# A change to a kernel

A Trainium2 kernel in Tile. Each change is traced through the code before it is run; then its result is given, and at the end why.

## The inputs

From the reference program:

~~~python
D_MODEL = 1024
BATCH = 1
SEQ = 1024
DEPTH = 2
HEAD_DIM = 64
D_ATTN = D_MODEL // 2
ATTN_HEADS = D_ATTN // HEAD_DIM
Q_BLOCK = 128
D_CONV = D_MODEL // 4
CONV_K = 3
D_POOL = D_MODEL // 4
POOL_WINDOWS = (2, 4, 8, 16)
POOL_GROUPS = len(POOL_WINDOWS)
POOL_GROUP_DIM = D_POOL // POOL_GROUPS
POOL_OUT_DIM = D_MODEL // POOL_GROUPS
N_BRANCHES = 3
D_FF = -(-8 * D_MODEL // (3 * 256)) * 256
EPS = 1e-6
IN_SIZES = (D_ATTN, D_ATTN, D_ATTN, ATTN_HEADS, D_CONV, D_CONV, D_CONV, D_POOL, N_BRANCHES * D_MODEL)
D_IN = sum(IN_SIZES)
IN_SPLITS = tuple(int(v) for v in np.cumsum(IN_SIZES)[:-1])
kernel_name = "fox_conv_pool_gated_hybrid"
_drawn_inputs = setup_inputs
def setup_inputs(seed: int = 0) -> dict:
    key = jax.random.key(seed)
    ks = jax.random.split(key, 16)
    nrm = lambda k, shape, fan_in: jax.random.normal(k, shape, jnp.float32) * (fan_in ** -0.5)
    return {
        "x": jax.random.normal(ks[0], (BATCH, SEQ, D_MODEL), jnp.float32),
        "norm_mix_g": 1.0 + 0.02 * jax.random.normal(ks[1], (DEPTH, D_MODEL), jnp.float32),
        "w_in": nrm(ks[2], (DEPTH, D_MODEL, D_IN), D_MODEL),
        "forget_b": jax.random.uniform(ks[3], (DEPTH, ATTN_HEADS), jnp.float32, 2.0, 5.0),
        "q_norm_g": 1.0 + 0.02 * jax.random.normal(ks[4], (DEPTH, HEAD_DIM), jnp.float32),
        "k_norm_g": 1.0 + 0.02 * jax.random.normal(ks[5], (DEPTH, HEAD_DIM), jnp.float32),
        "w_attn_out": nrm(ks[6], (DEPTH, D_ATTN, D_MODEL), D_ATTN),
        "conv_w": nrm(ks[7], (DEPTH, CONV_K, D_CONV), CONV_K),
        "w_conv_out": nrm(ks[8], (DEPTH, D_CONV, D_MODEL), D_CONV),
        "pool_w": nrm(ks[9], (DEPTH, POOL_GROUPS, POOL_GROUP_DIM, POOL_OUT_DIM), POOL_GROUP_DIM),
        "pool_scale": 1.0 + 0.1 * jax.random.normal(ks[10], (DEPTH, D_MODEL), jnp.float32),
        "w_o": nrm(ks[11], (DEPTH, D_MODEL, D_MODEL), D_MODEL),
        "norm_ffn_g": 1.0 + 0.02 * jax.random.normal(ks[12], (DEPTH, D_MODEL), jnp.float32),
        "w_ffn_in": nrm(ks[13], (DEPTH, D_MODEL, 2 * D_FF), D_MODEL),
        "w_ffn_out": nrm(ks[14], (DEPTH, D_FF, D_MODEL), D_FF),
    }
def setup_inputs(seed=0):
    import zlib
    import numpy as np
    out = dict(_drawn_inputs(seed))
    spreads = {}
    factors = {'q_norm_g': 8.0, 'k_norm_g': 8.0, 'norm_ffn_g': 3.173}
    for name, (base, spread) in spreads.items():
        noise = np.random.default_rng([zlib.crc32(name.encode()), seed]).standard_normal(out[name].shape)
        drawn = base * np.exp(spread * noise) if base else spread * noise
        out[name] = __import__('jax').numpy.asarray(drawn.astype(out[name].dtype))
    for name, factor in factors.items():
        out[name] = (out[name] * factor).astype(out[name].dtype)
    return out
~~~

## The kernel

This version passes the check below. Parts that the changes do not touch are left out, as marked.

~~~python
from collections import deque
from contextlib import ExitStack
import concourse.bass as bass
import concourse.tile as tile
from concourse import mybir
from concourse._compat import with_exitstack
from concourse.masks import make_identity
F32 = mybir.dt.float32
F32R = mybir.dt.float32r
AF = mybir.ActivationFunctionType
ALU = mybir.AluOpType
PSUM = bass.MemoryType.PSUM
DRAM = bass.MemoryType.DRAM
P = 128
S = 1024
D = 1024
KT = D // P
NH = 2
HN = S // NH
L = 2
HEADS = 8
HD = 64
PAIRS = HEADS // 2
DIN = 5640
OFF_Q, OFF_K, OFF_V, OFF_F = 0, 512, 1024, 1536
OFF_CX, OFF_CB, OFF_CC, OFF_PX, OFF_G = 1544, 1800, 2056, 2312, 2568
DFF = 2816
FB = DFF // P
EPS = 1e-6
NEG = -1.0e30
GROUPS = [(0, 2), (2, 5), (7, 5), (12, 5), (17, 5)]
OUT_COLS = {2: 4, 4: 2, 5: 1}
LOOK = 2
FINE = 4
QDEF = 5
# ... lines 36 to 41 stand in the diff
        self.fine = fine
        self.run = run
@with_exitstack
def trunk_kernel(ctx: ExitStack, tc: tile.TileContext, x, norm_mix_g, w_in, forget_b, q_norm_g, k_norm_g,
                 w_attn_out, conv_w, w_conv_out, pool_w, pool_scale, w_o, norm_ffn_g, w_ffn_in, w_ffn_out, out):
    nc = tc.nc
    V, A, G, T = nc.vector, nc.scalar, nc.gpsimd, nc.tensor
    const = ctx.enter_context(tc.tile_pool(name="const", bufs=1))
    dr = ctx.enter_context(tc.tile_pool(name="dr", bufs=1, space=DRAM))
    ps = ctx.enter_context(tc.tile_pool(name="ps", bufs=1, space=PSUM))
    idf = const.tile([P, P], F32, name="idf")
    make_identity(nc, idf)
    idr = const.tile([P, P], F32R, name="idr")
    V.tensor_copy(out=idr, in_=idf)
    cst = ExitStack()
    sp_ = cst.enter_context(tc.tile_pool(name="cst", bufs=1))
    stage = sp_.tile([P, P], F32, name="stage")
    maskr = const.tile([P, P], F32R, name="maskr")
    G.memset(stage, 0.0)
    G.affine_select(out=stage, in_=stage, pattern=[[-1, P]], compare_op=ALU.is_ge, fill=NEG, base=0,
                    channel_multiplier=1)
    V.tensor_copy(out=maskr, in_=stage)
    stage1 = sp_.tile([P, P], F32, name="stage1")
    G.memset(stage1, 1.0)
    ones = const.tile([P, P], F32R, name="ones")
    V.tensor_copy(out=ones, in_=stage1)
    stage2 = sp_.tile([P, P], F32, name="stage2")
    G.memset(stage2, 0.0)
    G.memset(stage2[0:64, 0:64], 1.0)
    G.memset(stage2[64:128, 64:128], 1.0)
    bones = const.tile([P, P], F32R, name="bones")
    V.tensor_copy(out=bones, in_=stage2)
    eps8 = const.tile([P, 1], F32, name="eps8")
    G.memset(eps8, EPS * D / P)
    def columns(src, n, name):
        t = const.tile([P, L, n], F32, name=name)
        nc.sync.dma_start(out=t, in_=src.rearrange("l (k p) -> p l k", p=P))
        return t
    gm = const.tile([P, L, KT], F32, name="gm")
    gf = const.tile([P, L, KT], F32, name="gf")
    psc = const.tile([P, L, KT], F32, name="psc")
    cw = const.tile([P, L, 3, 2], F32, name="cw")
# ... lines 84 to 108 stand in the diff
    xs = {}
    def xspill(m, n, src):
        t = dr.tile([P, HN], F32, tag=f"xs{m}{n}", name=f"xs{m}{n}")
        nc.sync.dma_start(out=t, in_=src)
        xs[m, n] = t
    plan = deque()
    loaded = deque()
    def load(spec, pool=None, tag="w", size=1024):
        pool, bufs = (wp, 3) if pool is None else (pool, 1)
        src, shape = spec[0:2]
        copies = spec[2] if len(spec) > 2 else 1
        cnt = shape[0] * shape[1]
        raw = wp.tile([P, 1024], F32, tag="wr", name="wr", bufs=2)
        rv = raw[:, 0:cnt]
        step_ = P // copies
        for c in range(copies):
# ... lines 125 to 134 stand in the diff
        rv = raw[:, 0:KT * HEADS].rearrange("p (a b) -> p a b", b=HEADS)
        nc.sync.dma_start(out=rv, in_=src)
# ... lines 137 to 144 stand in the diff
        for u in plan:
            if u in loaded_w:
                continue
            if pending and pending + len(u.specs) > LOOK:
                break
            loaded_w[u] = [load_f(s) if s[1] == "f" else load(s) for s in u.specs]
            pending += len(u.specs)
    loaded_w = {}
    current = [None]
    def step():
        while True:
            if current[0] is None:
                if not plan:
                    return False
                u = plan[0]
                if u not in loaded_w:
                    prefetch()
                w = loaded_w.pop(u)
# ... lines 163 to 172 left out
    def defer(fn, steps=3):
        later.append([steps, fn])
# ... lines 175 to 180 left out
    def drain():
        while step():
            pass
        while later:
            run_later(True)
    def wspec(src, rows, c0, cols):
        return (src[rows[0]:rows[1], c0:c0 + cols].rearrange("(k p) m -> p k m", p=P), ((rows[1] - rows[0]) // P, cols))
    wide_tags = ["d0", "d1", "d2", "pv", "qk", "pt", "qk", "pt"]
    dense_tags = [wide_tags]
    dense_at = [0]
    def dbank():
        tags = dense_tags[0]
        t = tags[dense_at[0] % len(tags)]
        dense_at[0] += 1
        return ps.tile([P, HN], F32, tag=t, name="dps", bufs=2 if t in ("qk", "pt") else 1)
    def mm3(dst, ws, rs, start=True, stop=True):
        n = len(ws)
        for k in range(n):
            (wh, wl), (rh, rl) = ws[k], rs[k]
            T.matmul(dst, lhsT=wh, rhs=rh, start=start and k == 0, stop=False)
            T.matmul(dst, lhsT=wh, rhs=rl, start=False, stop=False)
            T.matmul(dst, lhsT=wl, rhs=rh, start=False, stop=stop and k == n - 1)
# ... lines 203 to 214 stand in the diff
        return ys
    h = {}
    acc = {}
    def square_acc(pool, m, n, src):
        if m == 0:
            acc[n] = pool.tile([P, HN], F32, tag=f"acc{n}", name=f"acc{n}")
            A.activation(out=acc[n], in_=src, func=AF.Square)
        else:
            t = pool.tile([P, HN], F32, tag="sq", name="sq", bufs=2)
            A.activation(out=t, in_=src, func=AF.Square)
            (G if m < 6 else V).tensor_tensor(out=acc[n], in0=acc[n], in1=t, op=ALU.add)
# ... lines 226 to 232 stand in the diff
        T.matmul(pss, lhsT=ones, rhs=sh, start=True, stop=False)
# ... lines 234 to 240 stand in the diff
            hh = hp.tile([P, HN], F32R, tag=f"hh{k}{n}", name=f"hh{k}{n}")
            hl = hp.tile([P, HN], F32R, tag=f"hl{k}{n}", name=f"hl{k}{n}")
            hilo(hh, hl, hf, G if k % 2 else V)
            h[k, n] = (hh, hl)
            if spill:
                xspill(k, n, xt[k, n])
    def rhs_h(n):
        return [h[k, n] for k in range(KT)]
    def proj_unit(spec, evac, order=None):
        def run(w):
            wh, wl = w[0]
            for n in range(NH):
                b = dbank()
                rh = rhs_h(n)
                kf = KT // FINE
                for f in range(FINE):
                    mm3(b, [(wh[:, k, :], wl[:, k, :]) for k in range(f * kf, (f + 1) * kf)], rh[f * kf:(f + 1) * kf],
# ... lines 258 to 263 left out
    def merged_units(units):
        def run(w):
            gens, at = [], 0
            for u in units:
                gens.append(u.run(w[at:at + len(u.specs)]))
                at += len(u.specs)
            for n in range(NH):
                for u, g in zip(units, gens):
                    for _ in range(u.fine):
                        next(g)
                        yield
        return Unit([s for u in units for s in u.specs], run)
    stack = ExitStack()
    xp = stack.enter_context(tc.tile_pool(name="xp", bufs=1))
    def xtile(m, n):
        return xp.tile([P, HN], F32, tag=f"x{m}{n}", name=f"x{m}{n}")
    def first_weights(l):
        wn = w_in[l]
        u = Unit([wspec(wn, (0, D), c, P) for c in (OFF_Q, OFF_K)]
# ... lines 283 to 326 stand in the diff
        stack = ExitStack()
        ap = stack.enter_context(tc.tile_pool(name=f"ap{l}", bufs=1))
        dense_tags[0] = ["d0", "d1", "pv", "qk", "pt", "qk", "pt"]
        dense_at[0] = 0
        win = w_in[l]
        adr = {}
        tgate, spilled = {}, set()
        negc_dram = dr.tile([HEADS, S], F32, tag="negc", name="negc")
        sp = ap.tile([P, 2, HN], F32, tag="at", name="sp").rearrange("p a b -> p (a b)")[0:HEADS]
        def f_evac(n, b):
            cols = slice(n * HN, (n + 1) * HN)
            z = ap.tile([HEADS, HN], F32, tag="t0", name="z", bufs=2)
            e = ap.tile([HEADS, HN], F32, tag="t1", name="e")
            u = ap.tile([HEADS, HN], F32, tag="t2", name="u")
            ln = ap.tile([HEADS, HN], F32, tag="t3", name="ln")
# ... lines 342 to 350 stand in the diff
            V.tensor_tensor(out=z, in0=z, in1=ln, op=ALU.add)
            V.tensor_tensor_scan(out=sp[:, cols], data0=z, data1=z,
                                 initial=0.0 if n == 0 else sp[:, n * HN - 1:n * HN], op0=ALU.add, op1=ALU.bypass)
            G.dma_start(out=negc_dram[:, cols], in_=sp[:, cols])
        def f_run(w):
            hv, _ = w[0]
            for n in range(NH):
                b = dbank()
                for k in range(KT):
                    T.matmul(b, lhsT=hv[:, k, :], rhs=h[k, n][0], start=k == 0, stop=False)
                    T.matmul(b, lhsT=hv[:, k, :], rhs=h[k, n][1], start=False, stop=k == KT - 1)
                f_evac(n, b)
                yield
        f_unit = Unit([(win[:, OFF_F:OFF_F + HEADS].rearrange("(k p) m -> p k m", p=P), "f")], f_run)
# ... lines 365 to 381 stand in the diff
                else:
                    sq = ap.tile([P, HN], F32, tag="t1", name="qsq")
# ... lines 384 to 393 stand in the diff
                    waiting.append(job)
                else:
                    jobs = [waiting.pop(), job]
                    defer(lambda: scale_qk(jobs), Q0DEF)
            return evac
# ... lines 399 to 405 stand in the diff
                if y is None:
                    y = ap.tile([P, HN], F32, tag="t2", name="ry")
                    t = ap.tile([P, HN], F32, tag="t1", name="rt")
# ... lines 409 to 415 stand in the diff
            cols = slice(n * HN, (n + 1) * HN)
            gcol = (gqs if which == "q" else gk)[:, l:l + 1]
            V.scalar_tensor_tensor(out=qf, in0=qf, scalar=gcol, in1=r, op0=ALU.mult, op1=ALU.mult)
            lo, hi = slice(0, HD), slice(HD, P)
            if which == "q":
                qa = ap.tile([P, HN], F32R, tag="qa", name="qa", bufs=3)
                qb = ap.tile([P, HN], F32R, tag="qb", name="qb", bufs=3)
                A.copy(out=qa[lo], in_=qf[lo])
                A.copy(out=qb[hi], in_=qf[hi])
                V.tensor_tensor(out=qa[hi], in0=qf[lo], in1=qa[lo].bitcast(F32), op=ALU.subtract)
                V.tensor_tensor(out=qb[lo], in0=qf[hi], in1=qb[hi].bitcast(F32), op=ALU.subtract)
                d["qa", n], d["qb", n] = qa, qb
            else:
                A.copy(out=d["ka"][lo, cols], in_=qf[lo])
                A.copy(out=d["kb"][hi, cols], in_=qf[hi])
                A.copy(out=d["ka"][hi, cols], in_=qf[lo])
                A.copy(out=d["kb"][lo, cols], in_=qf[hi])
                V.tensor_tensor(out=d["kl"][lo, cols], in0=qf[lo], in1=d["ka"][lo, cols].bitcast(F32),
                                op=ALU.subtract)
                V.tensor_tensor(out=d["kl"][hi, cols], in0=qf[hi], in1=d["kb"][hi, cols].bitcast(F32),
                                op=ALU.subtract)
        def v_evac(p):
            def evac(n, b):
                vf = ap.tile([P, HN], F32, tag="t0", name="vf", bufs=2)
                A.copy(out=vf, in_=b)
                defer(lambda: turn_v(p, n, vf), VDEF)
            return evac
        def turn_v(p, n, vf):
            d = heads[p]
            tb = ps.tile([P, HN], F32, tag="d2", name="vtp")
            for j in range(4):
                T.transpose(tb[:, j * P:(j + 1) * P], vf[:, j * P:(j + 1) * P], idf)
            tv = tb.rearrange("p (j e c) -> p j e c", j=4, e=2)
            for e, nm in enumerate(("va", "vb")):
                dv = d[nm].rearrange("p (j c) -> p j c", c=P)[:, n * 4:(n + 1) * 4, :]
                A.copy(out=dv[:, :, 0:HD], in_=tv[:, :, e, :])
                V.tensor_tensor(out=dv[:, :, HD:P], in0=tv[:, :, e, :], in1=dv[:, :, 0:HD].bitcast(F32),
                                op=ALU.subtract)
        def qkv_units(p):
            return [proj_unit(wspec(win, (0, D), OFF_Q + p * P, P), qk_evac(p, "q")),
                    proj_unit(wspec(win, (0, D), OFF_K + p * P, P), qk_evac(p, "k")),
                    proj_unit(wspec(win, (0, D), OFF_V + p * P, P), v_evac(p))]
        def gate_evac(br, m, pool, bufs, spill):
            def evac(n, b):
                t = pool().tile([P, HN], F32, tag="tg", name="tg", bufs=bufs)
                A.activation(out=t, in_=b, func=AF.Tanh, scale=0.5)
                if spill:
                    td = dr.tile([P, HN], F32, tag=f"td{br}{m}{n}", name="td")
                    G.dma_start(out=td, in_=t)
                    spilled.add((br, m, n))
# ... lines 466 to 468 left out
        def gate_unit(bm, pool=lambda: ap, bufs=1, spill=True):
            br, m = bm
            return proj_unit(wspec(win, (0, D), OFF_G + br * D + m * P, P), gate_evac(br, m, pool, bufs, spill))
# ... lines 472 to 474 left out
        def load_negc(p):
            for c in range(NH):
# ... lines 477 to 484 left out
        def scores(ch):
            p, i, e = ch
            d = heads[p]
            qs, kh = (d["qa", i // 4], d["ka"]) if e == 0 else (d["qb", i // 4], d["kb"])
            tb = slice(i % 4 * P, (i % 4 + 1) * P)
            er = slice(e * HD, (e + 1) * HD)
# ... lines 491 to 493 left out
            for c, c0, c1 in chunks(i):
                qk = ps.tile([P, HN], F32, tag="qk", name="qk", bufs=2)
                last = c1 == n_s
                T.matmul(qk[:, 0:c1 - c0], lhsT=qs[:, tb], rhs=kh[:, c0:c1], start=True, stop=False)
                T.matmul(qk[:, 0:c1 - c0], lhsT=qs[er, tb], rhs=d["kl"][er, c0:c1], start=False, stop=not last)
                if last:
                    T.matmul(qk[:, c1 - c0 - P:c1 - c0], lhsT=idr, rhs=maskr, start=False, stop=True)
                V.tensor_tensor_reduce(out=lg[:, c0:c1], in0=qk[:, 0:c1 - c0], in1=negc[p, e, c][:, 0:c1 - c0], scale=1.0,
                                       scalar=-3.0e38, op0=ALU.add, op1=ALU.max, accum_out=mx[:, c:c + 1])
            if n_s <= HN:
                V.tensor_scalar(out=mx[:, 2:3], in0=mx[:, 0:1], scalar1=-1.0, scalar2=None, op0=ALU.mult)
            else:
                V.tensor_scalar(out=mx[:, 2:3], in0=mx[:, 0:1], scalar1=mx[:, 1:2], scalar2=-1.0, op0=ALU.max,
                                op1=ALU.mult)
            A.activation(out=lg[:, 0:n_s], in_=lg[:, 0:n_s], func=AF.Exp, bias=mx[:, 2:3], accum_out=mx[:, 3:4])
            V.reciprocal(out=mx[:, 3:4], in_=mx[:, 3:4])
            V.tensor_scalar(out=lg[:, 0:n_s], in0=lg[:, 0:n_s], scalar1=mx[:, 3:4], scalar2=None, op0=ALU.mult)
            return lg
        def turn(ch, lg):
            p, i, e = ch
            res = []
            for c, c0, c1 in chunks(i):
                n = (c1 - c0) // P
                pt = ps.tile([P, HN], F32, tag="pt", name="pt", bufs=2)
                for j in range(n):
                    T.transpose(pt[:, j * P:(j + 1) * P], lg[:, c0 + j * P:c0 + (j + 1) * P], idf)
                pp = ap.tile([P, 4, 2, P], F32R, tag="pp", name="pp", bufs=3)
                src = pt[:, 0:n * P].rearrange("p (j t) -> p j t", t=P)
                A.copy(out=pp[:, 0:n, 0, :], in_=src)
                V.tensor_tensor(out=pp[:, 0:n, 1, :], in0=src, in1=pp[:, 0:n, 0, :].bitcast(F32), op=ALU.subtract)
                res.append(pp)
            return res
        def values(ch, pps):
            p, i, e = ch
            vs = heads[p]["va" if e == 0 else "vb"]
            if e == 0:
                pvs[p, i] = ps.tile([P, 2, 2, P], F32, tag="pv", name="pv")
            pv = pvs[p, i]
            for c, c0, c1 in chunks(i):
                for j in range(c0 // P, c1 // P):
                    T.matmul(pv[:, e], lhsT=vs[:, j * P:(j + 1) * P], rhs=pps[c][:, j - c0 // P], start=j == 0, stop=j == i)
# ... lines 535 to 537 left out
            if i % 4 == 0:
                afs[p, n] = ap.tile([P, HN], F32, tag="af", name="af")
            af = afs[p, n]
            tmp = ap.tile([HD, 2, 2, P], F32, tag="tmpv", name="tmpv")
            A.copy(out=tmp, in_=pv[HD:P])
            V.tensor_tensor(out=tmp, in0=pv[0:HD], in1=tmp, op=ALU.add)
            for ee in range(2):
                V.tensor_tensor(out=af[ee * HD:(ee + 1) * HD, i % 4 * P:(i % 4 + 1) * P], in0=tmp[:, ee, 0],
                                in1=tmp[:, ee, 1], op=ALU.add)
            if i % 4 == 3:
                at = ap.tile([P, 2, HN], F32R, tag="at", name="at")
                hilo(at[:, 0, :], at[:, 1, :], af)
                adr[p, n] = dr.tile([P, 2, HN], F32R, tag=f"ad{p}{n}", name="ad")
                G.dma_start(out=adr[p, n], in_=at)
        gates = deque((br, m) for br in range(3) for m in range(KT))
# ... lines 553 to 557 left out
        plan.append(u0[2])
        plan.extend(some_gates(GATES[0]))
        drain()
        dense_tags[0] = ["d0", "d1"]
# ... lines 562 to 597 left out
        dense_tags[0] = wide_tags
# ... lines 599 to 605 left out
        for n in range(NH):
            for p in range(PAIRS):
                t = bp.tile([P, 2, HN], F32R, tag=f"a{p}{n}", name="art")
                G.dma_start(out=t, in_=adr[p, n])
# ... lines 610 to 615 left out
        def cc_evac(c):
            def evac(n, b):
                if n == 0:
                    cc_t[c] = wide(0, "cc")
                A.copy(out=cc_t[c][:, n * HN:(n + 1) * HN], in_=b)
            return evac
        def cx_evac(c):
            def evac(n, b):
# ... lines 624 to 629 left out
                V.tensor_tensor(out=z[:, 2 + o:2 + o + HN], in0=b, in1=cc_t[c][:, o:o + HN], op=ALU.mult)
                V.tensor_scalar(out=cv, in0=z[:, o:o + HN], scalar1=cw[:, l, 0, c:c + 1], scalar2=None, op0=ALU.mult)
                for j in (1, 2):
                    V.scalar_tensor_tensor(out=cv, in0=z[:, o + j:o + j + HN], scalar=cw[:, l, j, c:c + 1], in1=cv,
                                           op0=ALU.mult, op1=ALU.add)
            return evac
        def cb_evac(c):
            def evac(n, b):
                cv = cv_t[c][:, n * HN:(n + 1) * HN]
                V.tensor_tensor(out=cv, in0=b, in1=cv, op=ALU.mult)
                uh = up_.tile([P, HN], F32R, tag=f"cuh{c}{n}", name="cuh")
                ul = up_.tile([P, HN], F32R, tag=f"cul{c}{n}", name="cul")
                hilo(uh, ul, cv)
# ... lines 643 to 645 left out
        def px_evac(c):
            def evac(n, b):
# ... lines 648 to 650 left out
                A.copy(out=px_t[c][:, PADW + n * HN:PADW + (n + 1) * HN], in_=b)
                if n == 1:
# ... lines 653 to 657 left out
                    def shift_add(dst, src, sh, rows=slice(0, P)):
                        V.tensor_tensor(out=dst[rows, PADW:], in0=src[rows, PADW:], in1=src[rows, PADW - sh:-sh],
                                        op=ALU.add)
                    up = slice(HD, P)
                    shift_add(sa, px, 1)
                    if c == 0:
                        shift_add(sb, sa, 2, up)
                        res = ((slice(0, HD), sa), (up, sb))
                    else:
# ... lines 667 to 669 left out
                        res = ((slice(0, HD), sa), (up, sb))
                    for rows, s in res:
                        V.tensor_tensor(out=s[rows, PADW:PADW + 16], in0=s[rows, PADW:PADW + 16],
                                        in1=icnt[rows, c, :], op=ALU.mult)
                        V.tensor_tensor(out=s[rows, PADW:PADW + 16], in0=s[rows, PADW:PADW + 16],
                                        in1=px[rows, PADW:PADW + 16], op=ALU.subtract)
                        V.scalar_tensor_tensor(out=s[rows, PADW + 16:], in0=s[rows, PADW + 16:],
                                               scalar=rw[rows, c:c + 1], in1=px[rows, PADW + 16:], op0=ALU.mult,
                                               op1=ALU.subtract)
                    for nn in range(NH):
                        sc = slice(PADW + nn * HN, PADW + (nn + 1) * HN)
                        for e, (rows, s) in enumerate(res):
                            t = up_.tile([P, HN], F32R, tag=f"pd{2 * c + e}{nn}", name="pd")
                            orows = up if e == 0 else slice(0, HD)
                            A.copy(out=t[rows], in_=s[rows, sc])
                            V.tensor_tensor(out=t[orows], in0=s[rows, sc], in1=t[rows].bitcast(F32), op=ALU.subtract)
                            pd[2 * c + e, nn] = t
            return evac
        for c in range(2):
            plan.append(proj_unit(wspec(win, (0, D), OFF_CC + c * P, P), cc_evac(c)))
            plan.append(proj_unit(wspec(win, (0, D), OFF_CX + c * P, P), cx_evac(c)))
            plan.append(proj_unit(wspec(win, (0, D), OFF_CB + c * P, P), cb_evac(c)))
            plan.append(proj_unit(wspec(win, (0, D), OFF_PX + c * P, P), px_evac(c)))
        drain()
        cstack.close()
        gp = stack.enter_context(tc.tile_pool(name=f"gp{l}", bufs=1))
# ... lines 696 to 706 left out
        def merge_unit(mm):
            specs = [wspec(w_attn_out[l], (0, 512), mm * 2 * P, 2 * P)]
            def run(w):
                wh, wl = w[0]
                if mm % 2 == 0:
                    mh = mm // 2
                    side["c"] = load(wspec(w_conv_out[l], (0, 256), mh * 4 * P, 4 * P), gp, "wc")
                    src = pool_w[l, 2 * mh:2 * mh + 2].rearrange("g c d -> c g d")
                    side["p"] = load((src, (2, 256), 2), gp, "wq", 512)
                (ch, cl), (qh, ql) = side["c"], side["p"]
                for m in (2 * mm, 2 * mm + 1):
                    g = m // 2
                    c2 = slice(m % 2 * P, (m % 2 + 1) * P)
                    c4 = slice(m % 4 * P, (m % 4 + 1) * P)
                    rows = slice((g % 2) * HD, (g % 2 + 1) * HD)
                    for n in range(NH):
                        ts = [get_t(br, m, n) for br in range(3)]
                        ba, bc, bq = dbank(), dbank(), dbank()
                        mm3(ba, [(wh[:, k, c2], wl[:, k, c2]) for k in range(PAIRS)], [a_rhs[k, n] for k in range(PAIRS)])
                        mm3(bc, [(ch[:, k, c4], cl[:, k, c4]) for k in range(2)], [cu[k, n] for k in range(2)])
                        T.matmul(bq, lhsT=qh[:, g % 2, c2], rhs=pd[g, n], start=True, stop=False)
                        T.matmul(bq, lhsT=ql[rows, g % 2, c2], rhs=pd[g, n][rows], start=False, stop=True)
                        sums = []
                        for t, b in zip(ts, (ba, bc, bq)):
                            r = gp.tile([P, HN], F32, tag="mt", name="mt", bufs=4)
                            V.scalar_tensor_tensor(out=r, in0=t, scalar=1.0, in1=b, op0=ALU.add, op1=ALU.mult)
                            sums.append(r)
                        s = sums[0]
                        V.tensor_tensor(out=s, in0=s, in1=sums[1], op=ALU.add)
                        V.scalar_tensor_tensor(out=s, in0=sums[2], scalar=psc[:, l, m:m + 1], in1=s, op0=ALU.mult,
                                               op1=ALU.add)
                        hi = hp.tile([P, HN], F32R, tag=f"hh{m}{n}", name="mgh")
                        lo = hp.tile([P, HN], F32R, tag=f"hl{m}{n}", name="mgl")
                        A.activation(out=hi, in_=s, func=AF.Copy, scale=0.5)
                        V.scalar_tensor_tensor(out=lo, in0=s, scalar=0.5, in1=hi.bitcast(F32), op0=ALU.mult,
                                               op1=ALU.subtract)
                        mg[m, n] = (hi, lo)
                        yield
            return Unit(specs, run)
        for mm in range(4):
            plan.append(merge_unit(mm))
        drain()
        stack.close()
        stack = ExitStack()
        xp = stack.enter_context(tc.tile_pool(name=f"xp{l}", bufs=1))
        tp = stack.enter_context(tc.tile_pool(name=f"tp{l}", bufs=1))
        dense_tags[0] = ["d0", "d1", "d2", "pv", "pt", "pt"]
        xt = {}
        def wo_unit(m, n):
# ... lines 756 to 771 stand in the diff
                V.tensor_tensor(out=xt[m, n], in0=b, in1=xo, op=ALU.add)
                square_acc(tp, m, n, xt[m, n])
                yield
            return Unit([wspec(w_o[l], (0, D), m * P, P)], run)
        wfi, wfo = w_ffn_in[l], w_ffn_out[l]
        act = {}
        sil = {}
        def gt_evac(j):
            def evac(n, b):
                sil[n] = tp.tile([P, HN], F32, tag="w0", name="sil", bufs=4)
                A.activation(out=sil[n], in_=b, func=AF.Silu)
                sil[j, n] = sil[n]
            return evac
        def up_evac(j):
            def evac(n, b):
                s = sil[j, n]
                V.tensor_tensor(out=s, in0=b, in1=s, op=ALU.mult)
                ah = tp.tile([P, HN], F32R, tag="ah", name="ah", bufs=12)
                al = tp.tile([P, HN], F32R, tag="al", name="al", bufs=12)
                hilo(ah, al, s)
                act[j, n] = (ah, al)
            return evac
        def ff_units(j):
            return [proj_unit(wspec(wfi, (0, D), j * P, P), gt_evac(j)),
                    proj_unit(wspec(wfi, (0, D), DFF + j * P, P), up_evac(j))]
        def ffo_unit(j0, nj, m0, nm, halves, last):
            def run(w):
                wh, wl = w[0]
                for n in halves:
                    for m in range(m0, m0 + nm):
                        b = dbank()
                        c = slice((m - m0) * P, (m - m0 + 1) * P)
                        mm3(b, [(wh[:, k, c], wl[:, k, c]) for k in range(nj)], [act[j0 + k, n] for k in range(nj)])
                        V.tensor_tensor(out=xt[m, n], in0=b, in1=xt[m, n], op=ALU.add)
                        if last and l < L - 1:
                            square_acc(tp, m, n, xt[m, n])
                        yield
            return Unit([wspec(wfo, (j0 * P, (j0 + nj) * P), m0 * P, nm * P)], run)
        for n in range(NH):
            for m in range(KT):
                plan.append(wo_unit(m, n))
        for m in range(KT):
            step()
        norm(tp, 0, xt, gf[:, l], False)
        for m in range(KT):
            step()
        norm(tp, 1, xt, gf[:, l], False)
        u0 = ff_units(0)
        u1 = ff_units(1)
        plan.append(merged_units([u0[0], u0[1], u1[0]]))
        plan.append(u1[1])
        for gi, (j0, nj) in enumerate(GROUPS):
            if gi + 1 < len(GROUPS):
                plan.extend(ff_units(GROUPS[gi + 1][0]))
                nm = OUT_COLS[nj]
                for m0 in range(0, KT, nm):
                    plan.append(ffo_unit(j0, nj, m0, nm, range(NH), False))
# ... lines 829 to 832 left out
        for n in range(NH):
            for m0 in range(0, KT, OUT_COLS[nj]):
                plan.append(ffo_unit(j0, nj, m0, OUT_COLS[nj], (n,), True))
        if l < L - 1:
            next_first = first_weights(l + 1)
        for n in range(NH):
            for m in range(KT):
                step()
                if l == L - 1 and m % 4 == 3:
                    for i in range(4):
                        ob = tp.tile([P, HN], F32, tag="w0", name="ob", bufs=4)
                        b = dbank()
                        for k in range(4):
                            T.transpose(b[:, k * P:(k + 1) * P], xt[m - 3 + k, n][:, i * P:(i + 1) * P], idf)
                        A.copy(out=ob, in_=b)
                        nc.sync.dma_start(out=out[0, (n * 4 + i) * P:(n * 4 + i + 1) * P, m // 4 * HN:(m // 4 + 1) * HN],
                                          in_=ob)
            if l < L - 1:
                norm(tp, n, xt, gm[:, l + 1], True)
    stack.close()
_INS = ["x", "norm_mix_g", "w_in", "forget_b", "q_norm_g", "k_norm_g", "w_attn_out", "conv_w", "w_conv_out", "pool_w",
        "pool_scale", "w_o", "norm_ffn_g", "w_ffn_in", "w_ffn_out"]
_OUTS = [((1, S, D), "float32")]
def kernel(**inputs):
# ... lines 857 to 863 left out
    for name in _INS:
        a = _np.ascontiguousarray(inputs[name])
        arrays[f"in_{name}_dram"] = a
        args.append(nc.dram_tensor(f"in_{name}_dram", a.shape, _mybir.dt.from_np(a.dtype), kind="ExternalInput").ap())
    for i, (shape, dtype) in enumerate(_OUTS):
        dt = _mybir.dt.from_np(_np.dtype(dtype))
        args.append(nc.dram_tensor(f"out_{i}_dram", shape, dt, kind="ExternalOutput").ap())
# ... lines 871 to 875 left out
~~~

## The check

Each version is built for the chip and then run in the instruction-level simulator with its race detector on. The run must end, and the outputs must be finite and agree with the reference within bounds. A version can fail by a data race, a semaphore race, a deadlock, NaN or inf, wrong values, a read of memory that it has not written, or a refusal by the build. The simulator fills memory that was never written with NaN and refuses most reads of bytes that still belong to an earlier tile. Tile gives a tile its slot at its first write; tiles of one tag take their slots in the order in which the code first writes them, while other ready work may be reordered; a deadlock over slots is found when the kernel is built. The race detector takes semaphore waits and drains, with what follows from them, as order. Queue order serves between TensorE's matmuls and transposes, except in the row-tile case below; on another engine it does not order a compute instruction's write after an earlier compute instruction's read, whatever the distance. It also counts as data races, when nothing orders them, two engines on one PSUM bank and 32-partition quadrant, reads included; two matmuls from different row tiles of one tiling mode into one bank and quadrant; and two Pool instructions in which different Q7 cores both read or both write the same 16 partitions, the cores being counted from each operand's start partition. A wait on an engine's compute instruction covers its earlier compute instructions. Most reads of SBUF or PSUM bytes last written under another tensor's name are refused, padding included.

## Change 1, to the kernel above

~~~diff
--- before.py
+++ after.py
@@ -36,6 +36,9 @@
 Q0DEF = 5
 VDEF = 4
 GATES = (2, 3, 3, 3, 4)
+XW = 3
+GW = 3
+WAT = 0
 class Unit:
     def __init__(self, specs, run, fine=1):
         self.specs = specs
@@ -84,25 +87,7 @@
     gq = const.tile([P, L], F32, name="gq")
     gk = const.tile([P, L], F32, name="gk")
     fb = const.tile([HEADS, L], F32, name="fb")
-    G.dma_start(out=gm, in_=norm_mix_g.rearrange("l (k p) -> p l k", p=P))
-    for e in range(2):
-        G.dma_start(out=gq[e * HD:(e + 1) * HD, :], in_=q_norm_g.rearrange("l p -> p l"))
-        G.dma_start(out=gk[e * HD:(e + 1) * HD, :], in_=k_norm_g.rearrange("l p -> p l"))
-    G.dma_start(out=fb, in_=forget_b.rearrange("l p -> p l"))
-    G.dma_start(out=gf, in_=norm_ffn_g.rearrange("l (k p) -> p l k", p=P))
-    G.dma_start(out=psc, in_=pool_scale.rearrange("l (k p) -> p l k", p=P))
-    for l in range(L):
-        G.dma_start(out=cw[:, l], in_=conv_w[l].rearrange("j (c p) -> p j c", p=P))
     gqs = const.tile([P, L], F32, name="gqs")
-    rw = const.tile([P, 2], F32, name="rw")
-    icnt = const.tile([P, 2, 16], F32, name="icnt")
-    for g in range(4):
-        w = 2 << g
-        rows = slice((g % 2) * HD, (g % 2 + 1) * HD)
-        G.memset(rw[rows, g // 2:g // 2 + 1], 1.0 / w)
-        G.memset(icnt[rows, g // 2, :], 1.0 / w)
-        for c in range(w - 1):
-            G.memset(icnt[rows, g // 2, c:c + 1], 1.0 / (c + 1))
     cst.close()
     wp = ctx.enter_context(tc.tile_pool(name="wp", bufs=4))
     hp = ctx.enter_context(tc.tile_pool(name="hp", bufs=1))
@@ -125,10 +110,18 @@
             nc.sync.dma_start(out=rv[c * step_:(c + 1) * step_].rearrange("p (a b) -> p a b", b=shape[-1]), in_=src)
         hi = pool.tile([P, size], F32R, tag=tag + "h", name=tag + "h", bufs=bufs)
         lo = pool.tile([P, size], F32R, tag=tag + "l", name=tag + "l", bufs=bufs)
-        A.copy(out=hi[:, 0:cnt], in_=rv)
-        V.tensor_tensor(out=lo[:, 0:cnt], in0=rv, in1=hi[:, 0:cnt].bitcast(F32), op=ALU.subtract)
+        def split():
+            A.copy(out=hi[:, 0:cnt], in_=rv)
+            V.tensor_tensor(out=lo[:, 0:cnt], in0=rv, in1=hi[:, 0:cnt].bitcast(F32), op=ALU.subtract)
+        splits.append(split)
+        if not hold[0]:
+            release()
         view = lambda t: t[:, 0:cnt].rearrange("p (a b) -> p a b", b=shape[-1])
         return view(hi), view(lo)
+    splits, hold = [], [False]
+    def release():
+        while splits:
+            splits.pop(0)()
     def load_f(spec):
         src, shape = spec
         raw = wp.tile([P, 1024], F32, tag="wr", name="wr", bufs=2)
@@ -137,8 +130,12 @@
         hi = wp.tile([P, 1024], F32R, tag="wh", name="wh", bufs=3)
         hv = hi.rearrange("p (a b) -> p a b", b=P)
         G.memset(hi.bitcast(F32), 0.0)
-        V.tensor_copy(out=hv[:, :, 0:HEADS], in_=rv)
-        V.tensor_tensor(out=hv[:, :, 32:32 + HEADS], in0=rv, in1=hv[:, :, 0:HEADS].bitcast(F32), op=ALU.subtract)
+        def split():
+            V.tensor_copy(out=hv[:, :, 0:HEADS], in_=rv)
+            V.tensor_tensor(out=hv[:, :, 32:32 + HEADS], in0=rv, in1=hv[:, :, 0:HEADS].bitcast(F32), op=ALU.subtract)
+        splits.append(split)
+        if not hold[0]:
+            release()
         return hv, None
     def prefetch():
         pending = sum(len(u.specs) for u in plan if u in loaded_w)
@@ -203,12 +200,24 @@
     def hilo(hi, lo, src, eng=V):
         A.copy(out=hi, in_=src)
         eng.tensor_tensor(out=lo, in0=src, in1=hi.bitcast(F32), op=ALU.subtract)
-    def rsqrt_rep(ys, ts, psums, inv_n):
-        for y, b in zip(ys, psums):
-            A.activation(out=y, in_=b, func=AF.Ln, scale=inv_n)
-        for y, t in zip(ys, ts):
-            A.activation(out=y, in_=y, func=AF.Exp, scale=-0.5)
-            A.activation(out=t, in_=y, func=AF.Square)
+    section = []
+    def table(name, after):
+        with tc.issue_after(after.ins):
+            with ExitStack() as order:
+                if section:
+                    order.enter_context(tc.issue_after(section.pop().ins))
+                return A.preload_act_table_set(name)
+    def rsqrt_rep(ys, ts, psums, inv_n, after=None):
+        with ExitStack() as order:
+            if after is not None:
+                order.enter_context(tc.issue_after(table("natural_log_exp_and_others", after).ins))
+            for y, b in zip(ys, psums):
+                A.activation(out=y, in_=b, func=AF.Ln, scale=inv_n)
+            for y, t in zip(ys, ts):
+                last = A.activation(out=y, in_=y, func=AF.Exp, scale=-0.5)
+                A.activation(out=t, in_=y, func=AF.Square)
+        if after is not None:
+            section.append(last)
         for y, t, b in zip(ys, ts, psums):
             V.scalar_tensor_tensor(out=t, in0=b, scalar=-0.5 * inv_n, in1=t, op0=ALU.mult, op1=ALU.mult)
             V.scalar_tensor_tensor(out=y, in0=t, scalar=1.5, in1=y, op0=ALU.add, op1=ALU.mult)
@@ -226,7 +235,7 @@
     def norm(pool, n, xt, g, spill):
         sh = pool.tile([P, HN], F32R, tag="sh", name="sh")
         sl = pool.tile([P, HN], F32R, tag="sl", name="sl")
-        A.activation(out=sh, in_=acc[n], func=AF.Identity, bias=eps8[:, 0:1])
+        after = A.activation(out=sh, in_=acc[n], func=AF.Identity, bias=eps8[:, 0:1])
         V.scalar_tensor_tensor(out=sl, in0=acc[n], scalar=eps8[:, 0:1], in1=sh.bitcast(F32), op0=ALU.add,
                                op1=ALU.subtract)
         pss = dbank()
@@ -234,7 +243,7 @@
         T.matmul(pss, lhsT=ones, rhs=sl, start=False, stop=True)
         y = pool.tile([P, HN], F32, tag="ny", name="ny")
         t = pool.tile([P, HN], F32, tag="nt", name="nt")
-        r = rsqrt_rep([y], [t], [pss], 1.0 / D)[0]
+        r = rsqrt_rep([y], [t], [pss], 1.0 / D, after)[0]
         for k in range(KT):
             hf = pool.tile([P, HN], F32, tag="hf", name="hf", bufs=2)
             V.scalar_tensor_tensor(out=hf, in0=xt[k, n], scalar=g[:, k:k + 1], in1=r, op0=ALU.mult, op1=ALU.mult)
@@ -283,44 +292,92 @@
                  + [(wn[:, OFF_F:OFF_F + HEADS].rearrange("(k p) m -> p k m", p=P), "f")], None)
         plan.append(u)
         return u
+    mhalf = xp.tile([P, 1], F32, name="mhalf")
+    G.memset(mhalf, -0.5)
     xins = []
     for i in range(S // P):
         xins.append(xp.tile([P, D], F32, tag="xin", name="xin", bufs=8))
         nc.sync.dma_start(out=xins[i], in_=x[0, i * P:(i + 1) * P, :])
-        if i == 3:
+        if i == GW:
+            nc.sync.dma_start(out=gm, in_=norm_mix_g.rearrange("l (k p) -> p l k", p=P))
+        if i == XW:
             next_first = first_weights(0)
+            hold[0] = True
             prefetch()
-    warm = xp.tile([P, 1], F32, name="warm")
-    A.activation(out=warm, in_=eps8, func=AF.Ln)
-    for n in range(NH):
-        xin = xins[4 * n:4 * n + 4]
-        vs = xp.tile([P, 4], F32, tag="vs", name="vs", bufs=2)
-        ys = xp.tile([P, 4], F32, tag="ys", name="ys", bufs=2)
-        ts = xp.tile([P, 4], F32, tag="ts", name="ts", bufs=2)
-        for i in range(4):
+            hold[0] = False
+    for e in range(2):
+        nc.sync.dma_start(out=gq[e * HD:(e + 1) * HD, :], in_=q_norm_g.rearrange("l p -> p l"))
+        nc.sync.dma_start(out=gk[e * HD:(e + 1) * HD, :], in_=k_norm_g.rearrange("l p -> p l"))
+    nc.sync.dma_start(out=fb, in_=forget_b.rearrange("l p -> p l"))
+    nc.sync.dma_start(out=gf, in_=norm_ffn_g.rearrange("l (k p) -> p l k", p=P))
+    nc.sync.dma_start(out=psc, in_=pool_scale.rearrange("l (k p) -> p l k", p=P))
+    for l in range(L):
+        nc.sync.dma_start(out=cw[:, l], in_=conv_w[l].rearrange("j (c p) -> p j c", p=P))
+    xturned, diag = {}, {}
+    def turn_x(n):
+        dense_tags[0] = ["qk", "pt"]
+        xturned[n] = xp.tile([P, KT, HN], F32, tag=f"xt{n}", name="xt")
+        dgh = xp.tile([P, HN], F32R, tag="dgh", name="dgh", bufs=2)
+        dgl = xp.tile([P, HN], F32R, tag="dgl", name="dgl", bufs=2)
+        diag[n] = dgh, dgl
+        yss = []
+        for j in range(4):
+            xin = xins[4 * n + j]
+            cols = slice(j * P, (j + 1) * P)
+            vs = xp.tile([P, 1], F32, tag="vs", name="vs", bufs=4)
+            ys = xp.tile([P, 1], F32, tag="ys", name="ys", bufs=4)
             junk = xp.tile([P, D], F32, tag="junk", name="junk", bufs=2)
-            A.activation(out=junk, in_=xin[i], func=AF.Square, accum_out=vs[:, i:i + 1])
-        V.tensor_scalar(out=vs, in0=vs, scalar1=1.0 / D, scalar2=EPS, op0=ALU.mult, op1=ALU.add)
-        A.activation(out=ys, in_=vs, func=AF.Ln)
-        A.activation(out=ys, in_=ys, func=AF.Exp, scale=-0.5)
-        V.tensor_tensor(out=ts, in0=ys, in1=ys, op=ALU.mult)
-        V.scalar_tensor_tensor(out=ts, in0=vs, scalar=-0.5, in1=ts, op0=ALU.mult, op1=ALU.mult)
-        V.scalar_tensor_tensor(out=ys, in0=ts, scalar=1.5, in1=ys, op0=ALU.add, op1=ALU.mult)
-        for i in range(4):
-            V.tensor_scalar(out=xin[i], in0=xin[i], scalar1=ys[:, i:i + 1], scalar2=None, op0=ALU.mult)
-    for n in range(NH):
-        xin = xins[4 * n:4 * n + 4]
-        dense_tags[0] = ["d2", "pv", "qk", "pt", "qk", "pt"]
+            if n == 0:
+                V.tensor_tensor_reduce(out=junk, in0=xin, in1=xin, scale=1.0 / D, scalar=EPS, op0=ALU.mult, op1=ALU.add,
+                                       accum_out=vs)
+            else:
+                A.activation(out=junk, in_=xin, func=AF.Square, scale=D ** -0.5, accum_out=vs)
+                V.tensor_scalar(out=vs, in0=vs, scalar1=EPS, scalar2=None, op0=ALU.add)
+            G.tensor_tensor(out=ys, in0=vs, in1=mhalf, op=ALU.pow)
+            yss.append(ys)
+            for mh in range(2):
+                b = dbank()
+                for i in range(4):
+                    T.transpose(b[:, i * P:(i + 1) * P], xin[:, (4 * mh + i) * P:(4 * mh + i + 1) * P], idf)
+                A.copy(out=xturned[n][:, 4 * mh:4 * mh + 4, cols], in_=b.rearrange("p (m t) -> p m t", t=P))
+        for j, ys in enumerate(yss):
+            cols = slice(j * P, (j + 1) * P)
+            V.tensor_scalar(out=dgh[:, cols], in0=idf, scalar1=ys[:, 0:1], scalar2=None, op0=ALU.mult)
+            V.scalar_tensor_tensor(out=dgl[:, cols], in0=idf, scalar=ys[:, 0:1], in1=dgh[:, cols].bitcast(F32),
+                                   op0=ALU.mult, op1=ALU.subtract)
+    def first_norm(n):
+        dgh, dgl = diag[n]
+        rb = ps.tile([P, HN], F32, tag="d2", name="rb")
+        T.matmul(rb, lhsT=ones, rhs=dgh, start=True, stop=False)
+        T.matmul(rb, lhsT=ones, rhs=dgl, start=False, stop=True)
         for m in range(KT):
-            b = dbank()
-            for i in range(4):
-                T.transpose(b[:, i * P:(i + 1) * P], xin[i][:, m * P:(m + 1) * P], idf)
+            hf = xp.tile([P, HN], F32, tag="hf", name="hf", bufs=3)
+            V.scalar_tensor_tensor(out=hf, in0=xturned[n][:, m, :], scalar=gm[:, 0, m:m + 1], in1=rb, op0=ALU.mult,
+                                   op1=ALU.mult)
             hh = hp.tile([P, HN], F32R, tag=f"hh{m}{n}", name=f"hh{m}{n}")
             hl = hp.tile([P, HN], F32R, tag=f"hl{m}{n}", name=f"hl{m}{n}")
-            g = gm[:, 0, m:m + 1]
-            A.activation(out=hh, in_=b, func=AF.Identity, scale=g)
-            V.scalar_tensor_tensor(out=hl, in0=b, scalar=g, in1=hh.bitcast(F32), op0=ALU.mult, op1=ALU.subtract)
+            hilo(hh, hl, hf, G if m % 2 else V)
             h[m, n] = (hh, hl)
+            if n == 0 and m == WAT:
+                release()
+    def spill_turned(n):
+        for m in range(KT):
+            xspill(m, n, xturned[n][:, m, :])
+    turn_x(0)
+    first_norm(0)
+    spill_turned(0)
+    turn_x(1)
+    first_norm(1)
+    spill_turned(1)
+    rw = const.tile([P, 2], F32, name="rw")
+    icnt = const.tile([P, 2, 16], F32, name="icnt")
+    for g in range(4):
+        w = 2 << g
+        rows = slice((g % 2) * HD, (g % 2 + 1) * HD)
+        G.memset(rw[rows, g // 2:g // 2 + 1], 1.0 / w)
+        G.memset(icnt[rows, g // 2, :], 1.0 / w)
+        for c in range(w - 1):
+            G.memset(icnt[rows, g // 2, c:c + 1], 1.0 / (c + 1))
     V.tensor_scalar(out=gqs, in0=gq, scalar1=HD ** -0.5, scalar2=None, op0=ALU.mult)
     for l in range(L):
         stack.close()
@@ -342,9 +399,10 @@
             A.copy(out=z, in_=b[32:32 + HEADS, :])
             V.scalar_tensor_tensor(out=z, in0=b[0:HEADS, :], scalar=fb[:, l:l + 1], in1=z, op0=ALU.add, op1=ALU.add)
             V.scalar_tensor_tensor(out=e, in0=z, scalar=-1.0, in1=z, op0=ALU.mult, op1=ALU.min)
-            A.activation(out=e, in_=e, func=AF.Exp)
+            after = A.activation(out=e, in_=e, func=AF.Exp)
             V.tensor_scalar(out=u, in0=e, scalar1=1.0, scalar2=None, op0=ALU.add)
-            A.activation(out=ln, in_=u, func=AF.Ln)
+            with tc.issue_after(table("natural_log", after).ins):
+                section.append(A.activation(out=ln, in_=u, func=AF.Ln))
             V.scalar_tensor_tensor(out=u, in0=u, scalar=-1.0, in1=e, op0=ALU.add, op1=ALU.subtract)
             V.tensor_tensor(out=ln, in0=ln, in1=u, op=ALU.subtract)
             V.tensor_scalar(out=z, in0=z, scalar1=-1.0, scalar2=0.0, op0=ALU.mult, op1=ALU.max)
@@ -365,17 +423,18 @@
         heads = {}
         def pair_tiles(p):
             d = {}
-            for nm in ("ka", "kb", "kl", "va", "vb"):
+            for nm in ("va", "vb", "ka", "kb", "kl"):
                 d[nm] = ap.tile([P, S], F32R, tag=nm, name=f"{nm}{p}", bufs=2)
             heads[p] = d
         def qk_evac(p, which):
             def evac(n, b):
-                if which == "q" and n == 0:
-                    pair_tiles(p)
                 qf = ap.tile([P, HN], F32, tag="t0", name="qf", bufs=2)
                 A.copy(out=qf, in_=b)
                 if p == 0:
                     big = ap.tile([P, S], F32, tag="lg", name="qbig", bufs=3)
+                if which == "q" and n == 0:
+                    pair_tiles(p)
+                if p == 0:
                     pair = ap.tile([P, 4, 2, P], F32R, tag="pp", name="qpair", bufs=3).rearrange("p a b c -> p (a b c)")
                     sq, y, t = big[:, 0:HN], big[:, HN:S], big[:, 0:HN]
                     sh, sl = pair[:, 0:HN], pair[:, HN:S]
@@ -384,10 +443,10 @@
                     sh = ap.tile([P, HN], F32R, tag="t2", name="qsh")
                     sl = ap.tile([P, HN], F32R, tag="t3", name="qsl")
                     y = t = None
-                A.activation(out=sq, in_=b, func=AF.Square)
+                after = A.activation(out=sq, in_=b, func=AF.Square)
                 V.tensor_scalar(out=sh, in0=sq, scalar1=EPS, scalar2=None, op0=ALU.add)
                 V.scalar_tensor_tensor(out=sl, in0=sq, scalar=EPS, in1=sh.bitcast(F32), op0=ALU.add, op1=ALU.subtract)
-                job = (p, which, n, qf, sh, sl, y, t)
+                job = (p, which, n, qf, sh, sl, y, t, after)
                 if p > 0:
                     defer(lambda: scale_qk([job]), QDEF)
                 elif which == "q":
@@ -399,7 +458,7 @@
         waiting = []
         def scale_qk(jobs):
             psums, ys, ts = [], [], []
-            for (p, which, n, qf, sh, sl, y, t), tag in zip(jobs, ("d2", "pt")):
+            for (p, which, n, qf, sh, sl, y, t, after), tag in zip(jobs, ("d2", "pt")):
                 pss = ps.tile([P, HN], F32, tag=tag, name="pss", bufs=2 if tag == "pt" else 1)
                 T.matmul(pss, lhsT=bones, rhs=sh, start=True, stop=False)
                 T.matmul(pss, lhsT=bones, rhs=sl, start=False, stop=True)
@@ -409,7 +468,7 @@
                 psums.append(pss)
                 ys.append(y)
                 ts.append(t)
-            for job, r in zip(jobs, rsqrt_rep(ys, ts, psums, 1.0 / HD)):
+            for job, r in zip(jobs, rsqrt_rep(ys, ts, psums, 1.0 / HD, after if p == 0 else None)):
                 scale_one(*job[0:4], r)
         def scale_one(p, which, n, qf, r):
             d = heads[p]
@@ -756,16 +815,7 @@
             def run(w):
                 wh, wl = w[0]
                 xo = tp.tile([P, HN], F32, tag="al", name="xo", bufs=12)
-                if l == 0:
-                    xb = tp.tile([P, 4, P], F32, tag="ah", name="xb", bufs=12)
-                    nc.sync.dma_start(out=xb, in_=x[0, n * HN:(n + 1) * HN, m * P:(m + 1) * P].rearrange(
-                        "(i p) d -> p i d", p=P))
-                    xb_ps = ps.tile([P, HN], F32, tag="qk", name="xb_ps", bufs=2)
-                    for i in range(4):
-                        T.transpose(xb_ps[:, i * P:(i + 1) * P], xb[:, i, :], idf)
-                    A.copy(out=xo, in_=xb_ps)
-                else:
-                    nc.sync.dma_start(out=xo, in_=xs[m, n])
+                nc.sync.dma_start(out=xo, in_=xs[m, n])
                 b = dbank()
                 mm3(b, [(wh[:, k, :], wl[:, k, :]) for k in range(KT)], [mg[k, n] for k in range(KT)])
                 xt[m, n] = xtile(m, n)
~~~

### Trace

1. The hunks in diff order.
   - Constants `XW`, `GW`, `WAT` are added.
   - The small-parameter DMAs leave the Pool queue, and `rw`/`icnt` move later.
   - `load`/`load_f` put the hi/lo split into a closure. With `hold[0]` set it waits in `splits` (tags `wr` 2, `wh` 3, `wl` 3).
   - `table` and `rsqrt_rep(..., after)` add table preloads and issue edges on ScalarE.
   - `norm` passes `after`.
   - The start is rewritten: `mhalf`, `turn_x`, `first_norm`, `spill_turned` (tags `xt0`, `xt1`, `dgh`, `dgl`, `vs`, `ys`, `junk`, `hf`; PSUM `qk`, `pt`, `d2`; DRAM `xs{m}{n}`).
   - `f_evac` preloads `natural_log`.
   - `pair_tiles` is called later and its tags are reordered.
   - The `scale_qk` jobs gain `after`.
   - `wo_unit` reads `xs[m, n]` in both layers.

2. Held weights. `first_weights(0)` has three specs (Q, K, F). Its unit is first in `plan`, so `pending` is 0 and all three load. Raw tiles: Q takes one `wr` slot, K the other, and F needs a third from `bufs=2`. Does F's raw DMA wait for ever? Q's slot is freed by Q's split, which `release()` traces in `first_norm(0)` at `m == WAT` = 0. That split needs raw Q and the `wh`/`wl` slots. What precedes it needs xins 0 to 3 and `gm`. The loop issues xin 3, then `gm` (`i == GW`), then the weights (`i == XW`). Even if the Sync queue stood still at F's raw DMA, everything up to Q's split is already loaded. Xins 4 to 7 are needed only by `turn_x(1)`. There is no cycle.

3. Order of `wh`. `G.memset(hi.bitcast(F32), 0.0)` in `load_f` is still immediate, so F's `wh` is written first, then Q's and K's at release. Three tiles fit three slots. F's split closure writes columns 0:8 and 32:40 after the memset, through a tracked dependency. Each closure holds its own call's `hi`, `lo`, `rv`, so nothing is bound late. `hold[0] = False` follows, and no other load is traced before the release.

4. Is `release` defined in time? `splits, hold` and `release` are local names of the trunk, assigned before the first `prefetch()`. Closed.

5. Statistics. For n = 0, `tensor_tensor_reduce` gives the sum of x·x/1024 starting from `scalar=EPS`, the form `scores` uses with max and -3.0e38. For n = 1, Square with `scale=D ** -0.5` sums x²/1024 and EPS is added after. Both leave mean square plus EPS in `vs`. `G.tensor_tensor(out=ys, in0=vs, in1=mhalf, op=ALU.pow)` gives `vs ** -0.5`. Its operands are three [128,1] F32 SBUF tiles starting at partition 0, so each Q7 core touches its own partitions, and `mhalf` is memset by the same cores. Whether Pool accepts `pow` the Trainium skill does not say. This stays a residual risk.

6. Slots of `vs` and `ys`. Four `ys` are live until the diagonal loop and `bufs=4`. `turn_x(1)` allocates four more, and its first waits for a reader traced in `turn_x(0)`. There is no cycle. The two sets of `dgh`/`dgl` fit `bufs=2`.

7. The transpose. For j, mh, i, block `4*mh+i` of `xin` goes to `b[:, i*P:(i+1)*P]`, all four blocks of the bank. The copy puts it in `xturned[n][:, 4*mh:4*mh+4, cols]`, shapes [128,4,128] on both sides. After j = 3, mh = 1, all of [128,8,512] is written before `first_norm` reads `[:, m, :]`. `xin` is no longer scaled, so `xturned` is plain x.

8. The broadcast. `dgh[:, cols]` is idf times y per token partition, and `dgl` holds the remainder. The matmul with `ones` sums over partitions, so rb[p, t] = y[t]. Both operands are F32R tiles written by VectorE. All 512 columns are written, in four trips. `hf = xturned * gm * rb` has one PSUM tensor input and the scalar in SBUF, which meets the Trainium skill's PSUM page rule of at most one PSUM tensor input.

9. PSUM. `dense_tags[0] = ["qk", "pt"]` cycles two double-buffered tags and `rb` uses `d2`. The eight banks are as before. PE writes and ACT/DVE reads of one bank belong to one tile and are ordered by Tile.

10. Space at the start, per partition: xin 32 KiB, xt 32, dgh/dgl 8, junk 8, hf 6, giving 86 KiB. `wp` holds 8+12+12 = 32, `hp` 32 tiles of 2 KiB = 64, const about 3. The total is near 185 KiB against about 208, so it fits with room.

11. Late const tiles. `rw` and `icnt` are requested while `wp`, `hp` and `xp` are open. Tags such as `wh` and `hh00` are likewise first requested after later pools are open, because addresses are set at scheduling. They are written at the start, long before `px_evac` reads them. Memsets over the same rows start at the same partition, hence use the same cores.

12. Small DMAs on Sync. `gq`, `gk`, `fb`, `gf`, `psc`, `cw` are all written before the first traced reader. `gf` and `psc` collapse l and k into one step of 128 elements, and `cw` collapses j and c likewise. There is no cast, transpose or accumulate, so the DMA page's limits on HWDGE are met.

13. Spill. `xspill(m, n, xturned[n][:, m, :])` writes x[t, m·128+p] to `xs{m}{n}` for all 16 pairs. `wo_unit` in layer 0 reads exactly those in the same [P, HN] layout as the removed transpose produced. At the end of layer 0, `norm(..., True)` makes a second tile on each `xs` tag. Its write comes after the layer 0 read through the data: `xo` goes into the `xt[m, n]` that is spilled. `xp` closes after the spills are traced, and their reads of `xturned` hold its release.

14. Table ordering. `table` traces a preload after `after` and after the popped section end, and the Ln/Exp/Square instructions follow the preload. Could these edges close a cycle? Every target is already traced: `after` precedes the call, and `section` holds only past instructions. In `scale_qk`, `after` and `p` come from the last loop trip, whose Square was traced in `qk_evac`. All are ScalarE, and the edges only constrain issue. The preload writes no tile. A preload followed by another set's function is covered by the compiler back end's own load before activations, per the Trainium skill's ScalarE page. The names `natural_log` and `preload_act_table_set` belong to the builder and cannot be tested here.

15. `pair_tiles`. The call moves behind the copy to `qf` but still precedes every `defer`, so `heads[p]` exists for `scale_one` and `turn_v`. No first write moves with it. The job tuple now has nine members and both unpackings agree (`job[0:4]` is still p, which, n, qf).

16. Weighing. No printed line leads to a race, a lost value or a slot cycle. The riskiest new access is F's third raw tile on `wr` behind held splits, closed by `if n == 0 and m == WAT: release()` with xins 0 to 3 and `gm` issued earlier. What is left is builder acceptance of Pool `pow` and of the preload names. The forecast is a pass.

Verdict before the run: it passes the check (chance of passing: 80 in 100).

### Result

The version deadlocked.

~~~text
DeadlockException: Deadlock detected!
Tile z_593 (needed by I-597, InstTensorCopy from kernel.py::399) is waiting for a slot of tag 't0' of pool 'ap0' (bufs=2); all of that tag's slots are held by qf_532, qf_569.
Tile dps_745 (needed by I-746, InstMatmult from kernel.py::197) is waiting for a slot of tag 'pt' of pool 'ps' (bufs=2); all of that tag's slots are held by dps_673, pss_632.
Tile wr_1006 (needed by I-1007, InstDMACopy from kernel.py::110) is waiting for a slot of tag 'wr' (without tag= or offset=, a tile's tag is its name) of pool 'wp' (bufs=2); all of that tag's slots are held by wr_1000, wr_994.
Tile wh_996 (needed by I-998, InstTensorCopy from kernel.py::114) is waiting for a slot of tag 'wh' (without tag= or offset=, a tile's tag is its name) of pool 'wp' (bufs=3); all of that tag's slots are held by wh_497, wh_503, wh_741.
Tile dps_877 (needed by I-878, InstMatmult from kernel.py::197) is waiting for a slot of tag 'pv' of pool 'ps' (bufs=1); all of that tag's slots are held by dps_576.
Tile dps_906 (needed by I-907, InstMatmult from kernel.py::197) is waiting for a slot of tag 'qk' of pool 'ps' (bufs=2); all of that tag's slots are held by dps_610, dps_705.
If the tiles on a line above must be live at the same time, raise bufs= for their tag or give some of them another tag.
  line 921, in kernel: with _tile.TileContext(nc) as tc:
~~~

## Trying a fix

Step 14 checked only the edges' trace order, not slots. `z_593` is `f_evac`'s `z` for n = 0; both `t0` slots hold `qf_532` and `qf_569`, pair 0's Q and K. `scale_one` last uses them, in the `scale_qk` traced after `z`, with `pss_632`. That call's `table` pops `f_evac`'s Ln from `section`, so its own Ln and Exp must follow that Ln, which needs `z`: `z` waits for `qf`, `qf` for the scaling, the scaling for `z`. `section.append(A.activation(out=ln` with the new `after` argument set it off; the other lines queue behind. A repair must let `z` start while two `qf` live, keeping the table order. `af`, equally wide and unused before the values, costs no space, unlike `bufs=3`; it cures both halves.

~~~diff
--- before.py
+++ after.py
@@ -393,5 +393,5 @@
         def f_evac(n, b):
             cols = slice(n * HN, (n + 1) * HN)
-            z = ap.tile([HEADS, HN], F32, tag="t0", name="z", bufs=2)
+            z = ap.tile([HEADS, HN], F32, tag="af", name="z")
             e = ap.tile([HEADS, HN], F32, tag="t1", name="e")
             u = ap.tile([HEADS, HN], F32, tag="t2", name="u")
~~~

`z` no longer waits for `qf`, so the forget Ln can finish and the table edge is met; `qf` is then freed before the n = 1 evacuation. The second `z` waits only for the first scan, traced earlier, and the first real `af` comes after both. The slot is already 2 KiB, so space is unchanged. A use of `af` in a left-out line, or refusal of Pool `pow` or a preload name, remains the risk. A pass is likelier. Chance of passing: 77 in 100.

The patched version passed the check.

The run confirms that the cycle through `t0` is gone and that no second fault lay behind it; it was not run on a chip. Pool `pow` and both preload names were accepted. The patch cures the fault for the check and keeps the whole change. It gives up the two buffers of `z`, so the second waits for the first scan. That `af` is unused before the values guessed at left-out lines.

## Why change 1 failed

The deciding rule, that a slot wait and an issue edge together may close a cycle, follows from the code and the slot rule of the check: a tile gets its slot at its first write, and the slot is freed only by the last use of an earlier tile of the tag. Before the change tag `t0` was just as full, but nothing made `scale_qk` wait for `f_evac`, so the `qf` tiles could be freed first.

On a chip. The build stops while the instructions are being ordered, so no program exists and nothing reaches a chip.

The trace in hindsight. Step 14 is right that "Every target is already traced" and that "the edges only constrain issue", but the conclusion it drew from that, that they close no cycle, is false. It assumed that an edge to an earlier traced instruction cannot close a cycle, and did not ask whether that instruction could itself be waiting for a slot whose release lies behind the new edge.

The printed code shows where to look: `z` and `qf` share tag `t0` with `bufs=2`, and `defer(lambda: scale_qk(jobs), Q0DEF)` puts off the release. Step 2 looked for a slot cycle, but only on `wr`, and no step counted `t0`. Step 16's "No printed line leads to ... a slot cycle" is therefore false.

The space sum of step 10 recounts correctly, and the patched version adds nothing to it. Step 15's point that moving `pair_tiles` moves no first write stands.

To carry over. When a change adds issue edges between instructions, take each edge's target and list the tile slots that it and the instructions it depends on need. Check that no release of those slots waits, directly or through other work, for the edge, especially where deferred work frees them.
